# A change to a kernel

A Trainium2 kernel in raw Bass. Each change is traced through the code before it is run; then its result is given, and at the end why.

## The inputs

From the reference program:

~~~python
D_MODEL = 1024
BATCH = 1
SEQ = 256
DEPTH = 2
HEAD_DIM = 64
ATTN_Q_HEADS = 8
ATTN_KV_HEADS = 2
ATTN_GROUP = ATTN_Q_HEADS // ATTN_KV_HEADS
ATTN_WIDTH = ATTN_Q_HEADS * HEAD_DIM
ATTN_KV_WIDTH = ATTN_KV_HEADS * HEAD_DIM
WINDOW = 128
ATTN_BLOCK = 128
RWKV_HEADS = 8
RWKV_WIDTH = RWKV_HEADS * HEAD_DIM
DECAY_LORA = 64
ICLR_LORA = 64
GATE_LORA = 128
RWKV_SIZES = (RWKV_WIDTH, RWKV_WIDTH, RWKV_WIDTH, DECAY_LORA, ICLR_LORA, GATE_LORA)
RWKV_COLS = sum(RWKV_SIZES)
RWKV_LN_EPS = 64e-5
RET_HEADS = 8
RET_WIDTH = RET_HEADS * HEAD_DIM
RET_CHUNK = 128
ROPE_BASE = 10000.0
N_BRANCH = 3
IN_SIZES = (ATTN_WIDTH, ATTN_KV_WIDTH, ATTN_KV_WIDTH, RWKV_COLS,
            RET_WIDTH, RET_WIDTH, RET_WIDTH, RET_WIDTH, N_BRANCH * D_MODEL)
IN_WIDTH = sum(IN_SIZES)
D_FF = -((-8 * D_MODEL) // (3 * 256)) * 256
NORM_EPS = 1e-6
DEPTH_2 = 1
MIX_WIDTH = D_MODEL
MLSTM_WIDTH = MIX_WIDTH // 2
MLSTM_HEADS = 4
MLSTM_HEAD_DIM = MLSTM_WIDTH // MLSTM_HEADS
MLSTM_CHUNK = 128
def setup_inputs(seed=0):
    out = dict(first_inputs(seed))
    for name, value in second_inputs(seed + 1).items():
        if name != "x":
            out[name + "_2"] = value
    return out
def setup_inputs(seed=0):
    import zlib
    import numpy as np
    out = dict(_drawn_inputs(seed))
    spreads = {}
    factors = {'attn_q_norm_g': 8.0,
     'attn_k_norm_g': 8.0,
     'attn_sinks': 29.424,
     'rwkv_w2': 8.0,
     'rwkv_k_k': 7.343,
     'rwkv_k_a': 4.51,
     'rwkv_lnx_g': 4.644,
     'rwkv_lnx_b': 4.991,
     'b_ada_2': 2.696,
     'g_mix_2': 5.49,
     'conv_qk_b_2': 34.292,
     'mlstm_norm_g_2': 8.0,
     'conv_hy_b_2': 3.012,
     'hy_freq_2': 5.851,
     'hyena_norm_g_2': 8.0,
     'g_ffn_2': 5.645,
     'g_final_2': 8.007}
    for name, (base, spread) in spreads.items():
        noise = np.random.default_rng([zlib.crc32(name.encode()), seed]).standard_normal(out[name].shape)
        drawn = base * np.exp(spread * noise) if base else spread * noise
        out[name] = jnp.asarray(drawn.astype(out[name].dtype))
    for name, factor in factors.items():
        out[name] = (out[name] * factor).astype(out[name].dtype)
    return out
~~~

## The kernel

This version passes the check below. Parts that the changes do not touch are left out, as marked.

~~~python
import math
from contextlib import ExitStack
import numpy as np
import concourse.bass as bass
import concourse.mybir as mybir
from concourse.alu_op_type import AluOpType as ALU
F32 = mybir.dt.float32
U32 = mybir.dt.uint32
F32R = mybir.dt.float32r
ACT = mybir.ActivationFunctionType
AX = mybir.AxisListType.X
P = 128
T = 256
TT = T // P
D = 1024
# ... lines 16 to 43 left out
Q_ADA = [30, 31, 32, 33, 34, 37]
# ... lines 45 to 78 left out
def part_count(l, n, half=1):
    before = sum(2 if m in TILED else 1 for m in SPLIT if m < n)
    return FIRST_PARTS - 1 + PARTS * l + before + (half + 1 if n in TILED else 1)
def low_count(l, n, half=1):
# ... lines 83 to 94 left out
D_CS, D_CI, D_MASK, D_Z, D_SEL, D_IOTA, D_TOK, D_NT = 0, 1024, 2048, 3072, 3328, 3840, 4096, 4098
D_WORK, D_N = 3840, 4100
P2_GMIX, P2_GFFN, P2_GFIN, P2_BIN, P2_BG, P2_CQW, P2_CQB, P2_CHW, P2_CHB, P2_MN, P2_HBIAS, P2_HN, P2_HY = (
# ... lines 98 to 110 left out
    half = HD // 2
# ... lines 112 to 135 left out
def second_constants():
# ... lines 137 to 152 left out
    c[:33, D_Z:D_Z + T] = z.T
# ... lines 154 to 170 left out
def pack_second(a):
    rows = lambda v: np.concatenate([v, np.zeros((P - v.shape[0],) + v.shape[1:], v.dtype)], axis=0)
# ... lines 173 to 177 left out
    parts = [columns(a["g_mix_2"][0]), columns(a["g_ffn_2"][0]), columns(a["g_final_2"]), columns(bias),
# ... lines 179 to 181 left out
             rows(a["hy_b1_2"][0][:, None]), np.tile(a["hy_b2_2"][0][:, None], (2, 1)), np.tile(a["hy_freq_2"][0][:, None], (2, 1))]
    return np.concatenate(parts, axis=1)
def build(nc, io):
    ctx = ExitStack()
    with ctx:
# ... lines 187 to 193 left out
        def sem(name):
            return ctx.enter_context(nc.semaphore(name))
# ... lines 196 to 200 left out
        lora = sb("lora", [P, 1024])
# ... lines 202 to 212 left out
        PS = ctx.enter_context(nc.psum_tensor("PS", [P, 8, 512], F32))
# ... lines 214 to 300 left out
        ring_full = [sem(f"ring_full{n}") for n in range(2 * RING)]
        block_done = sem("block_done")
        const_loaded, par_loaded = sem("const_loaded"), sem("par_loaded")
        x_loaded, lora_loaded, con_loaded = sem("x_loaded"), sem("lora_loaded"), sem("con_loaded")
        bias_set, slot_freed = sem("bias_set"), sem("slot_freed")
        layer_go, layer_fin = sem("layer_go"), sem("layer_fin")
        xu_high, xu_low, rstd_ready = sem("xu_high"), sem("xu_low"), sem("rstd_ready")
        sq_ready, ss_ready, std_ready, h_ready = sem("sq_ready"), sem("ss_ready"), sem("std_ready"), sem("h_ready")
        act_taken, dve_taken, silu_ready = sem("act_taken"), sem("dve_taken"), sem("silu_ready")
        high_ready, low_dve, vec_order = sem("high_ready"), sem("low_dve"), sem("vec_order")
        half_taken = sem("half_taken")
        group_sums, group_taken = sem("group_sums"), sem("group_taken")
# ... lines 313 to 317 left out
        L = {n: sem(n) for n in names}
# ... lines 319 to 321 left out
         att_sq, att_ss, att_std, att_rs, att_wide, att_qk, att_tr, att_kv, sc_ready, sc_max, sc_exp, p_ready, pt_ready, pt_out, oa_ready, oa_out,
         rot_ready, rot_out, vr_ready, vr_out, dec_loaded, rs_ready, rs_out, oc_psum, oc_out, oc_sq, oc_ss, oc_std, oc_rs, oc_wide, oc_ready) = (L[n] for n in names)
        layer_sems = range(z_ready.num, oc_ready.num + 1)
        assert sorted(s.num for s in L.values()) == list(layer_sems)
        def done(l, q):
            return START + LAYER_BLOCKS * l + q + 1
        def bank(l, q):
            return (LAYER_BLOCKS * l + q) % 2
        def wide_banks(l, q):
            return (bank(l, q), 1) if q >= Q_DOWN else (4 + 2 * (q % 2), 2)
        def halves(l, q):
            at, n = wide_banks(l, q)
            return PS[:, at:at + n, 0:T], PS[:, at:at + n, T:2 * T]
        def full(l, n):
            return 32 * (LAYER_SLOTS // RING * l + n // RING + 1)
        def every_other(x, lev, odd):
            m = 1 << lev
            if len(x.shape) == 2:
                return x.rearrange("p (a s m) -> p a s m", s=2, m=m)[:, :, odd, :]
            return x.rearrange("p u (a s m) -> p u a s m", s=2, m=m)[:, :, :, odd, :]
        def head_step(blocks):
            return 32 if blocks == HB else 24
        def hrow(h):
            return slice(HD * (h % 2), HD * (h % 2) + HD)
        def matrix(t, h):
            return HEADS * t + HEADS // 2 * (h % 2) + h // 2
        c2 = w_(12288, D_WORK)
# ... lines 349 to 355 stand in the diff
        FILT, KF = w_(0, TT, 4, 512), w_(4096, TT, 2, 2, 512)
        HYW3, DELTA = w_(8192, 1024), w_(10240, 2048)
        def filter_tile(i):
            return i // 4 + 2 * (i % 2), i // 2 % 2, slice(64 * (i % 2), 64 * (i % 2) + 64)
        YF = w_(10240, TT, 2, 512)
        TMP = w_(8192, 4, 512)
        WIN = proj[:, 56:60, :].rearrange("p a b -> p (a b)").rearrange("p (a b) -> p a b", b=512)
        ZTOK = WIN
        YT_BANK = [6, 0, 7, 1]
        OUT_BANK = [3, 1, 0, 1]
        E2, SMASK, NUM = w_(0, 6, P), w_(1024, 2, 2, P), w_(1536, 2, T)
        def reached(d, j):
            return ((0, 2), (0, T)) if (d, j) == (0, 0) else ((4, 6), (0, T)) if (d, j) == (1, 1) else ((2, 3), (P, T)) if d == 0 else ((3, 4), (0, P))
        def e2_blocks(d, j):
            (lo, hi), _ = reached(d, j)
            return E2[:, lo:hi, :].rearrange("p q s -> p (q s)")
        def e2_block(d, j, t):
            (lo, _), (at, _) = reached(d, j)
            return E2[:, lo + t - at // P, :]
        HS2 = w_(2048, H2, T)
        LF, BB = (tri[:, n * 512:(n + 1) * 512].rearrange("p (a b) -> p a b", b=T) for n in range(2))
        VT2 = proj[:, 48:52, :].rearrange("p a b -> p (a b)").rearrange("p (a b) -> p a b", b=512)
        G4 = proj[:, 52:56, :]
        AA, NM, EMR, ZER = (proj[:, b:b + 2, :] for b in (0, 2, 4, 6))
        COLS = solve_tmp[:, 0:32]
        ACOL, ECOL = (COLS[:, c:c + 16].rearrange("p (d t h) -> p d t h", t=TT, h=H2) for c in (0, 16))
        RCOL = solve_tmp[:, 32:36]
# ... lines 383 to 416 left out
        def turn(m):
            return m - EXTRAS
        def expert_slot(m):
            at = PLACES[turn(m) % RING_E]
            if at < RING:
                return ring[:, at, :]
            return tri[:, 0:SLOT] if at == RING else more_slots[:, at - RING - 1, :]
        def place_full(m):
            return place_sems[PLACES[turn(m) % RING_E]]
        def expert_full(pair, m):
            return PLACE_BASE[PLACES[turn(m) % RING_E]] + 16 * (PAIR * EXPERT_SLOTS // RING_E * pair + turn(m) // RING_E + 1)
        def first_slot(m):
            return m + EXTRAS if m < EXTRA else m
        names2 = """two_loaded f_hid f_arg f_sin f_abs f_win f_h f_filt f_sum kf_ready kf_out
            sq2 ss2 std2 h2_ready out_ready act2 dve2 conv_ready conv_act gate_rows ln_rows rows_ready em_rows
            m_tr m_out m_s m_em m_den m_rs m_arg m_exp m_w m_num m_h
            z_tr z_out u2_ready yf_ready yt_ready z_ready2 r_sq r_ss r_std r_rs r_wide cat_ready
            tok2 tok2_out far_ready rt_logit rt_max rt_exp rt_prob rt_tr topk_done ix_ready ix_out diag_ready row_ready pick_ready xs_psum xs_out
            expert_slots xs_staged ge_ready hs_ready he_ready ht_ready ht_out ye_ready scattered
            vec2 out_done place6 place7 h2_scaled z_conv extra_a_full extra_b_full extra_c_full rows_made rows_taken part_sums xh2_ready xl2_ready high2_ready low2_ready""".split()
        again = list(L.values())
        S = {n: again[i - 1] if 0 < i <= len(again) else sem(n) for i, n in enumerate(names2)}
        (two_loaded, f_hid, f_arg, f_sin, f_abs, f_win, f_h, f_filt, f_sum, kf_ready, kf_out,
         sq2, ss2, std2, h2_ready, out_ready, act2, dve2, conv_ready, conv_act, gate_rows, ln_rows, rows_ready, em_rows,
         m_tr, m_out, m_s, m_em, m_den, m_rs, m_arg, m_exp, m_w, m_num, m_h,
         z_tr, z_out, u2_ready, yf_ready, yt_ready, z_ready2, r_sq, r_ss, r_std, r_rs, r_wide, cat_ready,
# ... lines 443 to 448 stand in the diff
        PLACE_BASE = [FULL2 + 32 * 5, FULL2 + 32 * 3, FULL2 + 32 * 4] + [0] * (RING_E - RING)
        def out_place(n):
            return (2, 2, 0, 0)[n]
        def out_full(n):
            return FULL2 + 32 * (4, 4, 5, 5)[n]
        YB = [6, 7, 0, 1]
        IN2_ORDER = [(0, 512), (512, 512), (2048, 16), (1024, 512), (2064, 512), (2576, 512), (3088, 512), (1536, 512)]
        IN2_BLOCKS = [0, 4, None, 8, 16, 20, 24, 12]
        SPLIT2 = [1, 3, 4, 5, 6, 7]
        XH2 = rounded("xh2", "con", 256, [KD, T])
        XL2 = rounded("xl2", "tri", 1024, [KD, T])
        in_proj, in_work = (lambda b: ("proj", b * T)), (lambda c: ("work", c))
        filter_time, beside_time = [in_work(8192 + 1024 * i) for i in range(4)], [in_proj(8), ("tri", 3072), in_work(3072), ("tri", 0)]
        HIGH2_AT = [[in_proj(36), in_proj(40), in_proj(44), in_proj(20)], [in_proj(24), in_proj(12), in_proj(16), ("tri", 3072)],
                    filter_time, beside_time, filter_time, beside_time]
        HIGH2 = {n: [rounded(f"high2_{n}_{i}", home, column, [2, 512])[:, :, :] for i, (home, column) in enumerate(at)]
                 for n, at in zip(SPLIT2, HIGH2_AT)}
        GATE_TILES = (4, 5)
        BESIDE_FILTERS = [3, 4, 6, 7]
        def second_sync(sp, load, by_rows):
            for n in range(TWO_SLOTS):
                if n < RING:
                    sp.wait_ge(block_done, BASE2 - (RING - 1 - n))
                elif n < 8:
                    sp.wait_ge(block_done, BASE2 + 2 * (n - RING + 1))
                else:
                    sp.wait_ge(block_done, BASE2 + 12 + 2 * ((n - 8) // 2))
                s = n % RING
                if n < 8:
                    at, cols = IN2_ORDER[n]
                    by_rows(io["w_in_2"][0][:, at:at + cols], s, cols)
                else:
                    s, half = out_place(n - 8), n % 2
                    by_rows(io["w_out_2"][0][:, 256 * (n - 8):256 * (n - 7)], s, 256, ring[:, s, 2048 * half:2048 * (half + 1)])
            def expert_load(e, n, m):
                if n < 8:
                    w = io[("w_gate_2", "w_up_2")[n // 4]][0][e]
                    rows = 2
                    w = w[rows * P * (n % 4):rows * P * (n % 4 + 1), :]
                else:
                    rows = 4
                    w = io["w_down_2"][0][e][rows * P * (n - 8):rows * P * (n - 7), :]
                sp.dma_start(expert_slot(m), w.rearrange("(p r) n -> p (r n)", r=rows)).then_inc(place_full(m), 16)
            def expert_half(e, dh, m):
                for d in (2, 3):
                    w = io["w_down_2"][0][e][4 * P * d:4 * P * (d + 1), 512 * dh:512 * (dh + 1)]
                    sp.dma_start(expert_slot(m)[:, 2048 * (d - 2):2048 * (d - 1)].rearrange("p (r n) -> p r n", n=512),
                                 w.rearrange("(p r) n -> p r n", r=4)).then_inc(place_full(m), 16)
            def first_down(d):
                return io["w_down_2"][0][0][4 * P * d:4 * P * (d + 1), :]
# ... lines 499 to 540 left out
            for t in range(TT):
                sp.wait_ge(out_ready, t + 1)
                sp.wait_ge(far_ready, t + 1)
                sp.dma_start(io["y"][P * t:P * (t + 1), :], OUT[:, t, :, :].rearrange("p h n -> p (h n)")).then_inc(out_done, 16)
# ... lines 545 to 547 left out
        def second_tensor(pe):
# ... lines 549 to 554 left out
            def unread(bank, times=1):
                for _ in range(times):
                    nt.matmul(PS[:, bank, 0:T], ones, con[:, 0:T], start=True, stop=True)
# ... lines 558 to 618 left out
                        if q == GATE_TILES[0]:
                            gate_rows_product()
                        continue
                    n, half = q // 2, q % 2
                    s, cols = n % RING, IN2_ORDER[n][1]
                    if half == 0:
                        pe.wait_ge(ring_full[s], FULL2 + 32 * (n // RING + 1))
                    m = cols // 4
                    if n in SPLIT2:
                        split_tile(q)
                        continue
                    product(q, lambda b, k: ring[:, s, cols * k + m * (2 * half + b):cols * k + m * (2 * half + b + 1)],
                            lambda k: hT[:, k, :], KD, 2, m, scaled)
            def filter_tiles(lo, hi):
                for i in range(lo, hi):
                    c, t, o = filter_tile(i)
                    if i >= 2:
                        pe.wait_ge(f_filt, i - 1)
                    nt.matmul(PS[:, 4 + i % 2, :], ARG[o, P * t:P * (t + 1)], HYW3[o, 512 * (c % 2):512 * (c % 2 + 1)], start=True, stop=True)\
                        .then_inc(f_h, 1)
            def filter_spectra(lo, hi):
                for i in range(lo, hi):
                    o, s, kt = i // 4, i // 2 % 2, i % 2
                    if i >= 4:
                        pe.wait_ge(kf_out, i - 3)
                    for t in range(TT):
                        mm = nt.matmul(PS[:, 4 + i % 4, :], CS[:, t, s, P * kt:P * (kt + 1)], FILT[:, t, 2 * o + s, :], start=(t == 0), stop=(t == 1))
# ... lines 646 to 658 stand in the diff
                    project(BESIDE_FILTERS[n], BESIDE_FILTERS[n] + 1)
                pe.wait_ge(f_sum, 2)
                filter_spectra(0, 8)
            def mlstm():
                pe.wait_ge(act2, 8)
                pe.wait_ge(kf_out, 6)
                for t in range(TT):
                    for b in range(H2):
                        mm = nt.transpose(PS[:, 4 + t, P * b:P * (b + 1)], proj[:, 8 + b, P * t:P * (t + 1)], ident)
                mm.then_inc(m_tr, 1)
                project(8, 9)
                pe.wait_ge(m_out, 2)
                pe.wait_ge(rows_ready, 2)
                for n, src in enumerate((AA, EMR)):
                    if n:
                        pe.wait_ge(em_rows, 1)
                    for d in range(2):
                        for t in range(TT):
                            at = 16 * n + 4 * (2 * d + t)
                            mm = nt.transpose(PS[:, 5, at:at + 4], src[0:H2, d, P * t:P * (t + 1)], ident[0:H2, 0:H2])
                mm.then_inc(m_tr, 1)
                pe.wait_ge(conv_act, 1)
                pe.wait_ge(kf_out, 8)
                for h in range(H2):
                    if h:
                        pe.wait_ge(m_exp, h)
                    sel = c2[0:H2, D_SEL + P * h:D_SEL + P * (h + 1)]
# ... lines 686 to 690 left out
                    if h == 0:
                        unread(7)
# ... lines 693 to 735 left out
            def hyena():
# ... lines 737 to 775 left out
                unread(4)
# ... lines 777 to 801 left out
                return mm
            def broad_rows(column):
                for k in range(KD):
                    mm = nt.transpose(PS[:, 4 + k // 4, P * (k % 4):P * (k % 4 + 1)], column(k).broadcast_to([P, P]), ident)
                mm.then_inc(rows_made, 1)
            def route():
                for k in range(KD):
                    if k == KD - 2:
                        pe.wait_ge(sq2, 3)
                        token_sums(6, SQ_ROUTE).then_inc(ss2, 1)
                    pe.wait_ge(h2_ready, KD + k + 1)
                    for t in range(TT):
                        mm = nt.matmul(PS[:, 2 + t, 0:COLUMN], TOKENS[:, k, P * t:P * (t + 1)], wrt_wide[k], start=(k == 0), stop=(k == KD - 1))
                mm.then_inc(rt_logit, 1)
                def turned_tokens(lo, hi):
                    for i in range(lo, hi):
                        t, g = i // 2, i % 2
                        for b in range(4):
                            mm = nt.transpose(PS[:, 4 + i, P * b:P * (b + 1)], TOKENS[:, 4 * g + b, P * t:P * (t + 1)], ident)
                        mm.then_inc(tok2, 1)
                turned_tokens(0, 2)
                pe.wait_ge(dve2, 4)
                unread(1)
                pe.wait_ge(rt_prob, 1)
                for t in range(TT):
                    mm = nt.transpose(PS[0:EXPERTS, 3, P * t:P * (t + 1)], LOG[:, t, :], ident)
                mm.then_inc(rt_tr, 1)
# ... lines 829 to 835 stand in the diff
                pe.wait_ge(topk_done, 2)
                for a in range(2):
                    mm = nt.matmul(PS[:, 4, EXPERTS * a:EXPERTS * (a + 1)], REP[:, a, :, :].rearrange("p a b -> p (a b)"),
                                   ident[0:EXPERTS, 0:EXPERTS], start=True, stop=True)
                mm.then_inc(ix_ready, 1)
            def index_row(slots):
                nt.matmul(PS[:, 3, slots], ones[0:EXPERTS, :], DIAG[0:EXPERTS, slots], start=True, stop=True).then_inc(row_ready, 1)
            def gather(lo, hi, bank, first=False):
                for k in range(lo, hi):
                    for t in range(TT):
                        if first and k == 0:
                            pe.wait_ge(pick_ready, t + 1)
                        mm = nt.matmul(PS[:, bank, PAIR * CAP * k:PAIR * CAP * (k + 1)], TOK[:, t, 2 * P * (k // 2) + k % 2:2 * P * (k // 2 + 1):2],
                                       PICK[:, t, :], start=(t == 0), stop=(t == TT - 1))
                return mm
            def hidden(x, pair, m, n=None):
                n, w = m % EXPERT_SLOTS if n is None else n, expert_slot(m)
                pe.wait_ge(place_full(m), expert_full(pair, m))
                for kk in range(2):
                    k = 2 * (n % 4) + kk
                    for j in range(4):
                        mm = nt.matmul(PS[32 * j:32 * j + 32, 2 + n // 4, :], x(k),
                                       w[:, F_E * kk + 512 * j:F_E * kk + 512 * (j + 1)], start=(k == 0), stop=(k == KD - 1))
                mm.then_inc(expert_slots, 1)
            def turned(e):
                pe.wait_ge(he_ready, e + 1)
                for c in range(4):
# ... lines 863 to 917 left out
            def first_expert():
# ... lines 919 to 927 left out
                for n in range(1, 8):
# ... lines 929 to 935 left out
                    elif n == 5:
                        pe.wait_ge(rows_taken, 1)
                        broad_rows(lambda k: p2[:, P2_GFIN + k:P2_GFIN + k + 1])
                pe.wait_ge(rows_taken, 2)
                turned(0)
                down_extras()
                pe.wait_ge(ye_ready, 2)
                scatter_all()
            def last_expert():
                e, pair = EXPERTS - 1, EXPERTS // PAIR - 1
                for n in range(8):
                    hidden(staged(1), pair, EXPERT_SLOTS + n)
                turned(e)
                for n in (8, 9):
                    down(pair, EXPERT_SLOTS + n)
                down_half(pair, EXPERT_SLOTS + 10, 0)
                pe.wait_ge(ye_ready, 2 * e + 1)
                for t in range(TT):
                    scatter(0, t).then_inc(scattered, 1)
                down_half(pair, EXPERT_SLOTS + 11, 1)
                pe.wait_ge(ye_ready, 2 * e + 2)
                for t in range(TT):
                    scatter(1, t).then_inc(scattered, 1)
            def experts():
                first_expert()
                expert(1, 0, 1)
                with pe.Fori(1, EXPERTS // PAIR - 1) as pair:
                    for par in range(PAIR):
                        expert(PAIR * pair + par, pair, par)
                expert(EXPERTS - 2, EXPERTS // PAIR - 1, 0)
                last_expert()
# ... lines 967 to 973 stand in the diff
            project_beside_filters()
            mlstm()
            hyena()
            out()
            pe.sem_inc(expert_slots, EXPERT_SLOTS)
            route()
            experts()
        def second_scalar(act):
            na = nc.scalar
            def root(n):
                act.wait_ge(ss2, (1, 3)[n - 1])
                at = (2, 6)[n - 1]
                na.activation(N_STAT, PS[:, at:at + TT, 0], ACT.Sqrt, bias=epsc, scale=1.0 / D).then_inc(std2, 1)
            def shifted():
                for k in range(KD):
                    act.wait_ge(h2_scaled, k + 1)
                    na.activation(hT[:, k, :], hT[:, k, :], ACT.Identity, bias=mod[:, k:k + 1]).then_inc(h2_ready, 1)
            def four_roots(n):
                act.wait_ge(r_ss, n)
                na.activation(G_STAT, spaced(2, 4 * TT, COLUMN), ACT.Sqrt, bias=epsc, scale=1.0 / P).then_inc(r_std, 1)
            def filter_loads():
                for half in range(2):
                    act.dma_start(HYW3[64 * half:64 * half + 64, :], io["hy_w3_2"][0][:, 1024 * half:1024 * half + 1024]).then_inc(two_loaded, 16)
                act.dma_start(DELTA, io["hy_deltas_2"].partition_broadcast(P).rearrange("p o n -> p (o n)")).then_inc(two_loaded, 16)
            def proj_out(lo, hi):
                for q in range(lo, hi):
                    act.wait_ge(block_done, BASE2 + q + 1)
                    at = IN2_BLOCKS[q // 2]
                    if q == GATE_TILES[0]:
                        for n in range(4):
                            ins = na.activation(G4[0:H2, n, :], PS[32 * n:32 * n + H2, 0, 0:T], ACT.Identity,
                                                bias=p2[32 * n:32 * n + H2, P2_BG:P2_BG + 1])
                        ins.then_inc(act2, 2)
                    if q in GATE_TILES:
                        continue
                    for b in range(2):
                        n = at + 2 * (q % 2) + b
                        ins = na.activation(proj[:, n, :], PS[:, q % 2, T * b:T * (b + 1)], ACT.Sigmoid if at == 12 else ACT.Identity,
                                            bias=p2[:, P2_BIN + n:P2_BIN + n + 1])
                    ins.then_inc(act2, 1)
            def filter_windows(lo, hi):
                for i in range(lo, hi):
                    c, t, _ = filter_tile(i)
                    if i >= 2:
                        act.wait_ge(f_filt, i - 1)
                    na.activation(WIN[:, i % 2, :], DELTA[:, 512 * c:512 * (c + 1)], ACT.Exp, scale=c3[:, D_NT - D_WORK + t:D_NT - D_WORK + t + 1]).then_inc(f_win, 1)
            def filter_spectra(lo, hi):
                for i in range(lo, hi):
                    o, s, kt = i // 4, i // 2 % 2, i % 2
# ... lines 1023 to 1028 stand in the diff
                for i in range(4):
                    ins = na.activation(HIGH2[n][i].rearrange("p k c -> p (k c)"), ring[:, s, 1024 * i:1024 * (i + 1)], ACT.Copy)
# ... lines 1031 to 1037 stand in the diff
            for n in range(2):
                proj_out(n, n + 1)
                act.wait_ge(f_arg, n + 1)
                arg = ARG[0:64 * (n + 1), :]
                na.activation(arg, arg, ACT.Sin).then_inc(f_sin, 1)
            proj_out(2, 3)
            act.wait_ge(f_abs, 1)
            for n in range(4):
                if n == 0:
                    filter_windows(0, 4)
                    high_weights(3)
                elif n > 1:
                    filter_windows(2 * n, 2 * n + 2)
                proj_out(BESIDE_FILTERS[n], BESIDE_FILTERS[n] + 1)
            act.wait_ge(f_h, 8)
            act.wait_ge(f_win, 8)
            high_weights(4)
            act.wait_ge(gate_rows, 1)
            na.activation(LF[0:H2], LF[0:H2], ACT.Exp, scale=-1.0).then_inc(ln_rows, 1)
            act.wait_ge(ln_rows, 1)
            na.activation(LF[0:H2], LF[0:H2], ACT.Ln, bias=onec[0:H2, :]).then_inc(ln_rows, 1)
            filter_spectra(0, 4)
            act.wait_ge(conv_ready, 1)
            na.activation(QK2, QK2, ACT.Silu).then_inc(conv_act, 1)
            filter_spectra(4, 8)
            act.wait_ge(m_tr, 1)
            for t in range(TT):
# ... lines 1065 to 1116 left out
            for t in range(TT):
                act.wait_ge(sq2, 4)
                act.wait_ge(part_sums, 3 + t)
                na.activation(N_STAT[:, t:t + 1], PARTS[:, 1, t:t + 1], ACT.Sqrt, bias=PARTS[:, 0, t:t + 1], scale=1.0 / D).then_inc(std2, 1)
            for t in range(TT):
                act.wait_ge(sq2, 5 + t)
                na.activation(OUT[:, t, 0, :], OUT[:, t, 0, :], ACT.Identity, scale=N_STAT[:, t:t + 1]).then_inc(out_ready, 1)
        def second_vector(dve):
            nv = nc.vector
            count = [0]
            def link(ins):
                count[0] += 1
                ins.then_inc(vec2, 1)
                dve.wait_ge(vec2, count[0])
            def add_squares(sq, n):
                x, part = slice(2 * n, 2 * n + 2), slice(2, 4) if n else slice(0, 2)
                link(nv.tensor_tensor(sq[:, part, :], xT[:, x, :], xT[:, x, :], ALU.mult))
                if n:
                    ins = nv.tensor_tensor(sq[:, 0:2, :], sq[:, 0:2, :], sq[:, part, :], ALU.add)
                    if n < 3:
                        link(ins)
                    else:
                        ins.then_inc(sq2, 1)
            def token_roots(n):
                dve.wait_ge(std2, n)
                return nv.reciprocal(N_STAT, N_STAT)
            def sine_argument(n):
# ... lines 1144 to 1150 stand in the diff
                link(nv.tensor_scalar(trn, arg, 1 / two_pi, None, ALU.mult))
                link(nv.tensor_scalar(trn, trn, big, None, ALU.add))
                link(nv.tensor_scalar(trn, trn, -big, None, ALU.add))
                link(nv.scalar_tensor_tensor(arg, trn, -c1, arg, ALU.mult, ALU.add))
                link(nv.scalar_tensor_tensor(arg, trn, -(two_pi - c1), arg, ALU.mult, ALU.add))
                pi = float(np.nextafter(np.float32(math.pi), np.float32(0)))
                nv.tensor_scalar(arg, arg, pi, -pi, ALU.min, ALU.max).then_inc(f_arg, 1)
            def low_weights2(n):
                s = n % RING
                dve.wait_ge(high2_ready, SPLIT2.index(n) + 1)
                for i in range(4):
                    c = slice(1024 * i, 1024 * (i + 1))
                    ins = nv.tensor_tensor(ring_low[:, s, c], ring[:, s, c], HIGH2[n][i].rearrange("p k c -> p (k c)").bitcast(F32), ALU.subtract)
# ... lines 1164 to 1182 stand in the diff
                        nv.scalar_tensor_tensor(lf, G4[0:H2, 1::2, :], -1.0, G4[0:H2, 1::2, :], ALU.mult, ALU.max).then_inc(gate_rows, 1)
                        conv(QK2, 0, P2_CQW, P2_CQB, 0, 4, 8)
                dve.wait_ge(f_filt, 8)
                for o in range(2):
                    f, b = FILT[:, :, 2 * o, :], FILT[:, :, 2 * o + 1, :]
                    link(nv.tensor_tensor(f, f, b, ALU.add))
                    nv.scalar_tensor_tensor(b, b, -2.0, f, ALU.mult, ALU.add).then_inc(f_sum, 1)
            def conv(dst, src, w, b, lo, hi, blocks):
                tap = lambda i, j: p2[:, w + blocks * j + i:w + blocks * j + i + 1]
                u = lambda i: proj[:, src + i, :]
                for i in range(lo, hi):
                    ins = nv.tensor_scalar(dst[:, i, :], u(i), tap(i, 1), p2[:, b + i:b + i + 1], ALU.mult, ALU.add)
                link(ins)
                for i in range(lo, hi):
                    y = dst[:, i, 1:T]
                    ins = nv.scalar_tensor_tensor(y, u(i)[:, 0:T - 1], tap(i, 0), y, ALU.mult, ALU.add)
                link(ins)
                for i in range(lo, hi):
                    y = dst[:, i, 0:T - 1]
                    ins = nv.scalar_tensor_tensor(y, u(i)[:, 1:T], tap(i, 2), y, ALU.mult, ALU.add)
                if src == 0 and hi == 8:
                    ins.then_inc(conv_ready, 1)
                else:
                    link(ins)
            def mlstm():
                f = G4[0:H2, 1::2, :]
# ... lines 1209 to 1266 left out
            def group_norm(n, x, gain, at, gate):
                dve.wait_ge(r_wide, n)
                wide = banks((4, 6)[n - 1], 2, 4, T)
                for b in range(4):
                    ins = nv.scalar_tensor_tensor(hT[:, at + b, :], x[:, b, :], p2[:, gain + b:gain + b + 1], wide[:, b, :], ALU.mult, ALU.mult)
# ... lines 1272 to 1276 left out
            def hyena():
                z = HX2[:, 8:12, :]
                dve.wait_ge(m_h, H2)
                for o in range(2):
# ... lines 1281 to 1291 left out
                    for half in range(2):
                        dve.wait_ge(yt_ready, 2 * o + half + 1)
                        for b in (half, half + 2):
                            ins = nv.scalar_tensor_tensor(z[:, b, :], z[:, b, :], p2[:, P2_HBIAS + 4 * o + b:P2_HBIAS + 4 * o + b + 1],
# ... lines 1296 to 1426 left out
            dve.wait_ge(two_loaded, 2 * 16)
            link(nv.scalar_tensor_tensor(gs1, mod[:, 8:16], 1.0, p2[:, P2_GMIX:P2_GMIX + KD], ALU.add, ALU.mult))
            link(nv.scalar_tensor_tensor(gs2, mod[:, 32:40], 1.0, p2[:, P2_GFFN:P2_GFFN + KD], ALU.add, ALU.mult))
# ... lines 1430 to 1445 left out
        def _(sp):
# ... lines 1447 to 1456 left out
            for l in range(LAYERS):
                for n in range(LAYER_SLOTS):
# ... lines 1459 to 1464 left out
                    if n in S_ADA:
                        by_rows(io["w_ada_2"][0].rearrange("d (l n) -> l d n", l=LAYERS)[l][:, 512 * S_ADA.index(n):512 * S_ADA.index(n) + 512], s, 512)
                    elif l + n == 0:
                        v = io["w_in"][0][:, IN_ORDER[0]:IN_ORDER[0] + 512].rearrange("(k p) n -> p k n", p=P)
                        r = ring[:, 0, :].rearrange("p (k n) -> p k n", n=512)
                        sp.dma_start(r[:, :, 0:256], v[:, :, 0:256]).then_inc(two_loaded, 16)
                        load(s, [(r[:, k:k + 4, 256:512], v[:, k:k + 4, 256:512]) for k in (0, 4)])
                    elif n < N_PROJ // 2:
                        by_rows(io["w_in"][l][:, IN_ORDER[n]:IN_ORDER[n] + 512], s, 512)
                        if (l, n) == (0, 1):
                            sp.dma_start(con[:, C_BD:], io["constants"][:, C_BD:]).then_inc(con_loaded, 16)
                    elif n < S_OUT:
                        by_rows(io[("w_attn_o", "w_rwkv_o", "w_ret_o")[S_MIX.index(n)]][l], s, D)
                    elif n < S_FFN:
                        by_rows(io["w_out"][l][:, 512 * (n - S_OUT):512 * (n - S_OUT + 1)], s, 512)
                    elif n < S_DOWN:
                        c = 256 * (n - S_FFN)
                        load(s, [(ring[:, s, 2048 * g:2048 * (g + 1)].rearrange("p (k n) -> p k n", n=256),
                                  io[("w_ffn_gate", "w_ffn_up")[g]][l][:, c:c + 256].rearrange("(k p) n -> p k n", p=P))
                                 for g in range(2)])
                    else:
                        c = P * (n - S_DOWN)
                        by_rows(io["w_ffn_down"][l][:, c:c + P], s, P)
# ... lines 1488 to 1516 left out
        def _(pe):
# ... lines 1518 to 1699 left out
            def lora_products():
                pe.wait_ge(lora_in, 2)
                for b in range(HB):
                    for half in range(2):
                        o = slice(64 * half, 64 * half + 64)
                        mm = nt.matmul(PS[:, 2 + 2 * half + b // 2, T * (b % 2):T * (b % 2 + 1)], lora[o, P * b:P * (b + 1)],
                                       proj[o, B_LORA, :], start=True, stop=True)
                mm.then_inc(lora_done, 2)
                for b in range(HB):
                    mm = nt.matmul(PS[:, 6 + b // 2, T * (b % 2):T * (b % 2 + 1)], lora[:, 512 + P * b:512 + P * (b + 1)],
# ... lines 1710 to 2018 left out
        def _(act):
# ... lines 2020 to 2094 left out
            def rwkv_chunk(t):
                act.wait_ge(rhs_ready, t + 1)
                if t == 0:
                    act.dma_start(tri[:, 0:HEADS * 3 * P], io["decay"]).then_inc(dec_loaded, 16)
# ... lines 2099 to 2141 left out
            def ffn(l):
                for n in range(N_FFN // 2):
# ... lines 2144 to 2161 left out
                    if n == 1 and l + 1 < LAYERS:
                        act.wait_ge(h_ready, 11 * l + 8)
                        act.dma_start(par[:, :], io["layer_params"][l + 1]).then_inc(par_loaded, 16)
                        act.dma_start(lora[:, :], io["layer_lora"][l + 1]).then_inc(lora_loaded, 16)
                high_weights(l, *range(S_DOWN + 2, LAYER_SLOTS))
            act.dma_start(xT[:, :, :], io["xT"]).then_inc(x_loaded, 16)
            act.dma_start(par[:, :], io["layer_params"][0]).then_inc(par_loaded, 16)
            act.wait_ge(bias_set, 3)
            na.activation(bias[:, 3:4], bias[:, 2:3], ACT.Copy)
            act.wait_ge(two_loaded, 16)
            for lo, hi in FIRST_COLUMNS:
                if lo == 256:
                    act.dma_start(con[:, 0:C_BD], io["constants"][:, 0:C_BD]).then_inc(const_loaded, 16)
# ... lines 2175 to 2180 left out
            act.dma_start(lora[:, :], io["layer_lora"][0]).then_inc(lora_loaded, 16)
            act.wait_ge(const_loaded, 16)
            act.dma_start(cond[:, :, :], io["cond"]).then_inc(const_loaded, 16)
            act.dma_start(mod[:, :], io["ada_bias"]).then_inc(const_loaded, 16)
            act.dma_start(p2, io["params_2"]).then_inc(two_loaded, 16)
# ... lines 2186 to 2216 left out
                tile_highs(l, 19)
                rwkv_decayed()
                proj_out(l, 18, 19)
                tile_highs(l, 20)
                proj_out(l, 19, 20)
                tile_highs(l, 21)
                attention(l)
                proj_out(l, 28, 30)
                rwkv_blocks_transposed(0)
                rwkv_blocks_transposed(1)
                rwkv_chunk(0)
                rwkv_chunk(1)
                rwkv_norm()
                retention()
                act.wait_ge(rot_out, 2)
                high_weights(l, S_OUT)
                act.wait_ge(oc_ready, 1)
                act.sem_inc(layer_fin, 1)
                high_weights(l, S_OUT + 1, S_FFN, S_FFN + 1)
                norm_groups(2 * l + 1)
                norm_root(2 * l + 1)
                ffn(l)
                if l + 1 < LAYERS:
                    high_weights(l + 1, 0)
            act.wait_ge(par_loaded, 16 * LAYERS)
            act.wait_ge(lora_loaded, 16 * LAYERS)
# ... lines 2243 to 2251 stand in the diff
            second_scalar(act)
        @block.vector
        def _(dve):
            nv = nc.vector
            count = [0]
            def link(ins):
                count[0] += 1
                ins.then_inc(vec_order, 1)
                dve.wait_ge(vec_order, count[0])
            def low_weights(l, n):
                c = slice(0, width(n))
                w = ring[:, n % RING, c]
                dve.wait_ge(high_ready, part_count(l, n))
                nv.tensor_tensor(ring_low[:, n % RING, c], w, high(n)[:, c].bitcast(F32), ALU.subtract).then_inc(low_dve, 1)
            def second_lows(half):
                lo, hi = 256 * half, 256 * half + 256
                dve.wait_ge(high_ready, part_count(0, 1))
                nv.tensor_tensor(first_columns(ring_low[:, 1, :], lo, hi), first_columns(ring[:, 1, :], lo, hi),
                                 first_columns(high(1), lo, hi).bitcast(F32), ALU.subtract).then_inc(low_dve, 1)
            def tile_lows(l, *qs):
                for q in qs:
                    n = q // 2
                    dve.wait_ge(high_ready, part_count(l, n, q % 2))
                    for b in range(2):
                        c = tile_columns(q, b)
                        cut = lambda a: a[:, n % RING, :].rearrange("p (k c) -> p k c", c=512)[:, :, c:c + P]
# ... lines 2278 to 2413 left out
            def ada_rows(l, n):
                dve.wait_ge(block_done, done(l, Q_ADA[n]))
                rows = PS[:, bank(l, Q_ADA[n]), :]
                if n == 0:
                    nv.tensor_copy(mod_rows[:, :], rows).then_inc(dve_taken, 1)
                else:
                    dve.wait_ge(dve_taken, taken_at(l, Q_ADA[n] - 1))
                    nv.tensor_tensor(mod_rows[:, :], rows, mod_rows[:, :], ALU.add).then_inc(dve_taken, 1)
# ... lines 2422 to 2710 left out
_NATURAL = ["w_ada_2", "w_in", "w_attn_o", "w_rwkv_o", "w_ret_o", "w_out", "w_ffn_gate", "w_ffn_up", "w_ffn_down",
            "w_in_2", "w_out_2", "hy_w1_2", "hy_w2_2", "hy_w3_2", "hy_deltas_2", "w_gate_2", "w_up_2", "w_down_2"]
def kernel(**inputs):
# ... lines 2714 to 2729 left out
    arrays["constants_2"] = second_constants()
    nc = bacc.Bacc("TRN2", target_bir_lowering=False, num_devices=1, dynamic_dma_scratch_size=1024)
    io = {}
    for n, v in arrays.items():
        v = arrays[n] = np.ascontiguousarray(v)
        io[n] = nc.dram_tensor(f"in_{n}", v.shape, mybir.dt.from_np(v.dtype), kind="ExternalInput").ap()
    io["y"] = nc.dram_tensor("out_y", (T, D), F32, kind="ExternalOutput").ap()
    build(nc, io)
    r = run_bass_kernel_spmd(nc, [{f"in_{n}": v for n, v in arrays.items()}], core_ids=[0])
    return np.ascontiguousarray(r.results[0]["out_y"])[None]
~~~

## The check

Each version is built for the chip and then run in the instruction-level simulator with its race detector on. The run must end, and the outputs must be finite and agree with the reference within bounds. A version can fail by a data race, a semaphore race, a deadlock, NaN or inf, wrong values, a read of memory that it has not written, or a refusal by the build. The simulator fills memory that was never written with NaN and refuses most reads of bytes that still belong to an earlier tile.

## Change 1, to the kernel above

~~~diff
--- before.py
+++ after.py
@@ -349,7 +349,7 @@
         c3 = cond.rearrange("p k n -> p (k n)")[:, 0:D_N - D_WORK]
         wrt = cond.rearrange("p k n -> p (k n)")[:, 264:264 + KD * EXPERTS].rearrange("p (k e) -> p k e", e=EXPERTS)
         p2 = w_(16384, P2_N)
-        hyw1, hyw2 = lora[0:33, 384:448], lora[0:64, 256:384]
+        hyw1, hyw2, features = lora[0:33, 384:448], lora[0:64, 256:384], lora[0:33, 0:T]
         ARG, TRN = lora[:, 512:768], lora[:, 768:1024]
         CS, CI = (c2[:, c:c + 1024].rearrange("p (a s n) -> p a s n", s=2, n=T) for c in (D_CS, D_CI))
         MASK2 = c2[:, D_MASK:D_MASK + 1024]
@@ -443,6 +443,7 @@
          tok2, tok2_out, far_ready, rt_logit, rt_max, rt_exp, rt_prob, rt_tr, topk_done, ix_ready, ix_out, diag_ready, row_ready, pick_ready, xs_psum, xs_out,
          expert_slots, xs_staged, ge_ready, hs_ready, he_ready, ht_ready, ht_out, ye_ready, scattered,
          vec2, out_done, place6, place7, h2_scaled, z_conv, extra_a_full, extra_b_full, extra_c_full, rows_made, rows_taken, part_sums, xh2_ready, xl2_ready, high2_ready, low2_ready) = (S[n] for n in names2)
+        features_loaded = sem("features_loaded")
         BASE2 = START + LAYERS * LAYER_BLOCKS
         FULL2 = 32 * LAYERS * LAYER_SLOTS // RING
         place_sems = ring_full + [place6, place7]
@@ -646,13 +647,11 @@
                     mm.then_inc(kf_ready, 1)
             def project_beside_filters():
                 project(0, 1, 0)
-                pe.wait_ge(two_loaded, 11 * 16)
-                nt.matmul(PS[0:64, 3, 0:T], hyw1, c2[0:33, D_Z:D_Z + T], start=True, stop=True).then_inc(f_hid, 1)
                 project(1, 2)
-                unread(5, 2)
                 pe.wait_ge(f_sin, 1)
-                nt.matmul(PS[:, 3, T:2 * T], hyw2, ARG[0:64, :], start=True, stop=True).then_inc(f_hid, 1)
+                nt.matmul(PS[:, 4, T:2 * T], hyw2, ARG[0:64, :], start=True, stop=True).then_inc(f_hid, 1)
                 project(2, 3)
+                pe.wait_ge(two_loaded, 7 * 16)
                 pe.wait_ge(f_sin, 2)
                 for n in range(4):
                     filter_tiles(2 * n, 2 * n + 2)
@@ -829,7 +828,7 @@
                 turned_tokens(2, 4)
                 pe.wait_ge(dve2, 4)
                 residual_banks((2, 3))
-                unread(2)
+                unread(2, 5)
                 pe.wait_ge(tok2_out, 4)
                 pe.wait_ge(diag_ready, 1)
                 index_row(slice(0, PAIR * CAP))
@@ -967,7 +966,8 @@
             unread(5, 2)
             pe.wait_ge(sq2, 1)
             token_sums(2, SQ1[:, 0:8:7, :]).then_inc(ss2, 1)
-            unread(5)
+            pe.wait_ge(features_loaded, 4 * 16)
+            nt.matmul(PS[0:64, 4, 0:T], hyw1, features, start=True, stop=True).then_inc(f_hid, 1)
             pe.wait_ge(sq2, 2)
             token_rows(2)
             unread(5, 2)
@@ -1023,6 +1023,7 @@
                     act.wait_ge(kf_ready, i + 1)
                     na.activation(KF[:, kt, o, s, :], PS[:, 4 + i % 4, :], ACT.Copy).then_inc(kf_out, 1)
             act.dma_start(c2, io["constants_2"][:, 0:D_WORK]).then_inc(two_loaded, 16)
+            filter_loads()
             def high_weights(n):
                 s = n % RING
                 act.wait_ge(ring_full[s], FULL2 + 32 * (n // RING + 1))
@@ -1031,7 +1032,6 @@
                 ins.then_inc(high2_ready, 1)
             root(1)
             shifted()
-            filter_loads()
             act.wait_ge(h2_ready, KD)
             na.activation(XH2[:, :, :], hT[:, :, :], ACT.Copy).then_inc(xh2_ready, 1)
             high_weights(1)
@@ -1144,7 +1144,7 @@
                 dve.wait_ge(f_hid, n + 1)
                 rows = slice(0, 64 * (n + 1))
                 arg, trn = ARG[rows, :], TRN[rows, :]
-                link(nv.tensor_scalar(arg, PS[rows, 3, T * n:T * (n + 1)], p2[rows, P2_HY + n:P2_HY + n + 1], p2[rows, P2_HY + 2:P2_HY + 3], ALU.add, ALU.mult))
+                link(nv.tensor_scalar(arg, PS[rows, 4, T * n:T * (n + 1)], p2[rows, P2_HY + n:P2_HY + n + 1], p2[rows, P2_HY + 2:P2_HY + 3], ALU.add, ALU.mult))
                 big = 1.5 * 2.0 ** 23
                 two_pi = 2 * math.pi
                 c1 = 6.28125
@@ -1164,19 +1164,19 @@
                 ins.then_inc(low2_ready, 1)
             def filters():
                 lf = LF[0:H2]
+                sine_argument(0)
                 dve.wait_ge(xh2_ready, 1)
                 nv.tensor_tensor(XL2[:, :, :], hT[:, :, :], XH2[:, :, :].bitcast(F32), ALU.subtract).then_inc(xl2_ready, 1)
                 low_weights2(1)
-                dve.wait_ge(two_loaded, 11 * 16)
+                sine_argument(1)
+                dve.wait_ge(two_loaded, 7 * 16)
                 nv.scalar_tensor_tensor(DELTA, DELTA, -1.0, DELTA, ALU.mult, ALU.max).then_inc(f_abs, 1)
-                sine_argument(0)
-                sine_argument(1)
                 for i in range(8):
                     c, t, _ = filter_tile(i)
                     dve.wait_ge(f_h, i + 1)
                     dve.wait_ge(f_win, i + 1)
                     nv.scalar_tensor_tensor(FILT[:, t, c, :], WIN[:, i % 2, :], 0.05, PS[:, 4 + i % 2, :], ALU.add, ALU.mult).then_inc(f_filt, 1)
-                    if i == 1:
+                    if i == 3:
                         low_weights2(3)
                     elif i == 5:
                         dve.wait_ge(act2, 6)
@@ -2243,9 +2243,10 @@
             act.wait_ge(two_loaded, 2 * 16)
             act.dma_start(c3, io["constants_2"][:, D_WORK:D_N]).then_inc(two_loaded, 16)
             act.dma_start(wrt, io["router"]).then_inc(two_loaded, 16)
-            act.dma_start(hyw1, io["hy_w1_2"][0]).then_inc(two_loaded, 16)
+            act.dma_start(hyw1, io["hy_w1_2"][0]).then_inc(features_loaded, 16)
+            act.dma_start(features, io["constants_2"][0:33, D_Z:D_Z + T]).then_inc(features_loaded, 16)
             for half in range(2):
-                act.dma_start(hyw2[:, 64 * half:64 * half + 64], io["hy_w2_2"][0]).then_inc(two_loaded, 16)
+                act.dma_start(hyw2[:, 64 * half:64 * half + 64], io["hy_w2_2"][0]).then_inc(features_loaded, 16)
             na.activation(bias[:, 3:4], onec, ACT.Sqrt)
             act.wait_ge(dve_taken, taken_at(LAYERS - 1, LAYER_BLOCKS - 1))
             act.wait_ge(layer_go, LAYERS)
~~~

### Trace

1. The hunks, in order.
- A new name `features` = `lora[0:33, 0:256]`.
- A new semaphore `features_loaded`.
- PE `project_beside_filters`: the first filter product and its `two_loaded` wait of 11*16 go, `unread(5, 2)` goes, the second product moves from bank 3 to bank 4, and a wait `two_loaded >= 7*16` is added.
- PE `route`: `unread(2)` becomes `unread(2, 5)`.
- PE start of the second network: `unread(5)` is replaced by a wait `features_loaded >= 64` and the hyw1 product into `PS[0:64, 4, 0:T]`.
- ACT: `filter_loads()` moves ahead of `root(1)` and `shifted()`.
- DVE `sine_argument`: bank 3 becomes 4.
- DVE `filters`: the sine arguments move earlier, the wait becomes 7*16, and `low_weights2(3)` moves from i==1 to i==3.
- ACT loads: hyw1, features and the two hyw2 halves signal `features_loaded`.

2. Columns of `lora`. `features` takes 0:256, hyw2 256:384, hyw1 384:448, ARG 512:768 and TRN 768:1024, so there is no overlap. The layer use `lora[o, P*b:P*(b+1)]` covered 0:512, so hyw2 already overwrote that same operand. The features DMA is issued at the same point, between the hyw1 and hyw2 loads. Its 33 rows by 256 columns of float32 come from `constants_2[0:33, D_Z:D_Z+T]`, which `c[:33, D_Z:D_Z + T] = z.T` fills. The product has K=33, M=64, N=256, the same shape as before.

3. `features_loaded` increments: hyw1 16, features 16, hyw2 16 and 16, a total of 64. The only wait is `4 * 16`, the whole total. The Trainium skill's DMA page says that only the full increment means all data landed, and that DMAs complete in no issue order. Waiting for all of them satisfies that. The second product reads hyw2 later on the same PE, so it is covered too.

4. Bank 4. PE writes `[0:64, 4, 0:T]`, and DVE reads it after `f_hid >= 1`. The second write, `[:, 4, T:2T]`, waits on `f_sin >= 1`. ACT gives that after `f_arg >= 1`, which follows the DVE read. The two sit in one bank with start=True, but neither accumulates afterwards, so clearing written-bits harms nothing. `filter_tiles(0, 2)` then writes bank 4 after `f_sin >= 2`, which follows `f_arg` 2 and so the second read. Projection outputs shown are in banks 0 and 1. The dummy products in between use bank 5. Apart from `lora_products`, the earlier owners of bank 4 stand in lines left out.

5. Does the new order on DVE close a cycle? `sine_argument(0)` waits `f_hid` 1. PE gives that before any projection, after its own `sq2`, `ss2` work and the features DMA. DVE then waits `xh2_ready`, which ACT gives after `shifted()`, which needs nothing from the sine. `low_weights2(1)` waits `high2_ready` 1, which ACT gives before its `proj_out(0, 1)`. `sine_argument(1)` waits `f_hid` 2: PE needs `project(0)`, `project(1)` and `f_sin` 1; ACT gives `f_sin` 1 after `proj_out(0)` and `f_arg` 1. All are upstream. There is no cycle.

6. `low_weights2(3)` at i==3: DVE reaches it after `f_h >= 4` and `f_win >= 4`. PE issues tiles 2 and 3 before `project(4, 5)`. Slot 3's tiles are q=6 and 7, projected in trips n=2 and n=3. ACT's `high_weights(3)` stands after `filter_windows(0, 4)`, whose i=3 waits `f_filt >= 2`, already given. For n=2, PE issues tiles 4 and 5 (needing `f_filt` 3 and 4), then project(6), which needs the lows DVE made after i=3. This closes too.

7. `filter_loads()` moved earlier. HYW3 is work 8192:9216 and DELTA is work 10240:12288. ACT has waited `dve_taken` for the last block and `layer_go >= LAYERS` before the second network. HIGH2 for tile 1 lies in proj, so its writes do not meet these columns; the `filter_time` places are written by `high_weights(4)`, after `f_h` 8 and `f_win` 8. Where SQ1 lies is in a left-out line, so nothing is decided on that.

8. Count `two_loaded`. Before the change: the SP load of the first 256 columns (1), p2 (2), c3 (3), wrt (4), hyw1 (5), hyw2 twice (6, 7), c2 (8), HYW3 twice (9, 10), DELTA (11). This agrees with the old waits of `11 * 16`, so no unseen increment belongs in the sum. After the change three of them moved: 11 - 3 = 8. What remains is SP load, p2, c3, wrt, c2, HYW3 low, HYW3 high and DELTA, totalling 128. The new waits are `7 * 16` = 112, on PE and on DVE. Only three DMAs left this semaphore, though four increments go to the new one; the fourth is the new features DMA, which never counted here.

9. Can 112 be met with a load missing? ACT's `act.wait_ge(two_loaded, 2 * 16)` stands before c3, so the first two are complete. The next six, c3, wrt, c2, HYW3 low, HYW3 high and DELTA, are issued by ACT with no wait on `two_loaded` printed between them. They give 96, and the wait needs 80 of those. If DELTA is last, 112 is met with DELTA unlanded; if HYW3 high is slow, DELTA's engine increments fill the count. The skill's DMA page warns of exactly this: with several DMAs in flight on one semaphore, a later one's early increments can fill the count for an earlier one. Issue order on one queue does not restore completion order.

10. Does another edge cover the missing load? On DVE the wait is followed at once by `nv.scalar_tensor_tensor(DELTA, DELTA, -1.0, DELTA, ...)`, which reads and writes DELTA. The preceding waits, `f_hid`, `xh2_ready` and `high2_ready`, come from PE and ACT; ACT issued the DMA, but issuing it is not completion. On PE, `filter_tiles(0, 2)` reads HYW3 after `7 * 16` and `f_sin` 2, neither of which signals HYW3's arrival. No printed line waits for 128. The suspicion stands: different increments can meet the wait, and a data race on DELTA or HYW3 follows behind it.

11. Other waits on this semaphore: `act.wait_ge(two_loaded, 16)` precedes the p2 load on ACT, and both waits for `2 * 16` concern loads after which ACT itself waits before issuing c3. Each is therefore met by one fixed set. The 7*16 waits are the only ones short of their in-flight total.

12. `unread(2, 5)` repeats the same product into bank 2 on the same PE, at the same place as before. `N_STAT` is read from banks 2 and 3 by `root(1)`, where bank 4 plays no part. Nothing is added here.

13. Weighing. The ordering of banks, the new operand and the wait cycles close. The count does not: 8 loads, waits for 7. That holds on every schedule as a lack of order, even where timing happens to deliver all the data. The ambiguous wait comes before the unordered reads of DELTA and HYW3, so a semaphore race is the likely first report, with a data race on DELTA as the alternative.

Verdict before the run: it fails with a semaphore race (chance of passing: 6 in 100).

### Result

The version failed with a semaphore race.

~~~text
SemaphoreRace: DVE (I-13125) waits for semaphore $209 two_loaded >= 112, which can be met by Activation (I-10999) (incremented it to 80), Activation (I-11000) (incremented it to 96), Activation (I-11001) (incremented it to 112) and also by Activation (I-11000) (incremented it to 96), Activation (I-11001) (incremented it to 112), Activation (I-11002) (incremented it to 128): on hardware the wait may pass after either.
~~~

## Trying a fix

Steps 8 to 10 found it. In the message, DVE waits for `two_loaded` >= 112 (`7 * 16`), but the Activation increments run on to 128: the one to 128 can stand in for the one to 80. Eight loads remain, so both printed waits, on DVE and on PE, have to ask for `8 * 16`.

~~~diff
--- before.py
+++ after.py
@@ -652,5 +652,5 @@
                 nt.matmul(PS[:, 4, T:2 * T], hyw2, ARG[0:64, :], start=True, stop=True).then_inc(f_hid, 1)
                 project(2, 3)
-                pe.wait_ge(two_loaded, 7 * 16)
+                pe.wait_ge(two_loaded, 8 * 16)
                 pe.wait_ge(f_sin, 2)
                 for n in range(4):
@@ -1170,5 +1170,5 @@
                 low_weights2(1)
                 sine_argument(1)
-                dve.wait_ge(two_loaded, 7 * 16)
+                dve.wait_ge(two_loaded, 8 * 16)
                 nv.scalar_tensor_tensor(DELTA, DELTA, -1.0, DELTA, ALU.mult, ALU.max).then_inc(f_abs, 1)
                 for i in range(8):
~~~

128 is the sum of all eight increments and the highest value in the message, so one fixed set meets each wait, and HYW3 and DELTA have landed before their readers. All eight loads are issued before ACT needs anything from these waiters, so no cycle forms. What remains is a hidden second fault: the earlier `filter_loads()` may meet left-out users of the work columns, or bank 4 may have an unseen earlier reader. Chance of passing: 84 in 100.

The patched version passed the check.

The run confirms that waits for the full total clear the message, with bank 4 and the earlier `filter_loads()` in place; the patched version was not run on a chip. It cures the fault and takes back no part of the change beyond the two counts. PE now also waits for `DELTA`, which `filter_tiles` does not read. The two waits were raised together, so neither hunk is proven alone. The printed code shows no other wait to mend.

## Why change 1 failed

Engines finish a DMA independently, so increments of loads in flight on one semaphore can fill the count for one another; a wait that counts loads in flight stands for a fixed set only when the increment of every load that it does not count is ordered after the wait or after the increments that it does count. No printed line orders the last loads here in either way, so the wait has to count all eight. The message shows the two sets, and the Trainium skill's DMA page shows how one load can fill the count for another. Before the change, `11 * 16` counted every load on both engines and protected `DELTA` and `HYW3`. A chip can read unlanded data from either under the lower count; that damage was not run.

The trace in hindsight. The forecast before the run of the change was right. Steps 8 and 9 decided it, and both hold: the count of eight loads and the finding that the lower wait can be met with one of them missing. The message names the DVE wait alone; PE's equal wait in `project_beside_filters` follows from the same count, and the patched version raises it too. The pass closes, for the simulator, the doubts left by step 4 (earlier owners of bank 4) and step 7 (where SQ1 lies), both of which rest on left-out lines. The alternative named in step 13, a data race on `DELTA`, has the same cause and was not reported for the patched version.

To carry over. When DMA loads move from one semaphore to another, recount what remains on the old one separately from what the new one receives, and make each wait count every load on that semaphore, those that landed earlier included, that is ordered neither after the wait nor after the loads that it counts.
